# A change to a kernel

A Trainium2 kernel in raw Bass. Each change is traced through the code before it is run; then its result is given, and at the end why.

## The inputs

From the reference program:

~~~python
D_MODEL = 1024
BATCH = 1
SEQ = 256
DEPTH = 4
GRID_W = 64
CTX_LEN = 256
N_MIXERS = 3
N_A = (DEPTH + 2) // 3
N_B = (DEPTH + 1) // 3
N_C = DEPTH // 3
D_FF = 2816
FFN_CONV = 3
A_HEADS = 16
A_KV_HEADS = 4
A_HEAD_DIM = 64
A_WINDOW = 128
A_BLOCK = 128
ROPE_BASE = 10000.0
B_HEADS = 8
B_HEAD_DIM = 128
B_CONV = 3
B_CHUNK = 64
C_HEADS = 4
C_KEY_DIM = 128
C_VAL_DIM = 256
C_GATE_RANK = 16
C_GATE_TAU = 16.0
C_CHUNK = 64
NORM_EPS = 1e-5
DN_ALPHA = (2 * DEPTH) ** 0.25
DN_BETA = (8 * DEPTH) ** -0.25
kernel_name = 'hybrid_interleaved_swa_gdn_gla_prefix_dit'
~~~

The reference program's inputs, by name, type and shape:

~~~text
x: float32 [1, 256, 1024]
c: float32 [1, 1024]
ctx: float32 [1, 256, 1024]
c_ctx: float32 [1024]
ada_w: float32 [4, 1024, 6144]
ada_b: float32 [4, 6144]
ln_g: float32 [4, 2, 1024]
ln_b: float32 [4, 2, 1024]
ffn_w_up: float32 [4, 1024, 5632]
ffn_conv_w: float32 [4, 3, 2816]
ffn_conv_b: float32 [4, 2816]
ffn_w_down: float32 [4, 2816, 1024]
attn_w_qkv: float32 [2, 1024, 1536]
attn_sink: float32 [2, 16]
attn_w_o: float32 [2, 1024, 1024]
gdn_w_in: float32 [1, 1024, 4128]
gdn_conv_w: float32 [1, 3, 3072]
gdn_a_log: float32 [1, 2, 8]
gdn_dt_bias: float32 [1, 2, 8]
gdn_norm_w: float32 [1, 128]
gdn_w_o: float32 [1, 1024, 1024]
gla_w_in: float32 [1, 1024, 3104]
gla_w_gate2: float32 [1, 2, 16, 512]
gla_gate_b: float32 [1, 2, 512]
gla_norm_w: float32 [1, 256]
gla_w_o: float32 [1, 1024, 1024]
~~~

## The kernel

This version passes the check below. Parts that the changes do not touch are left out, as marked.

~~~python
from contextlib import ExitStack, contextmanager
import numpy as np
import concourse.bass as bass
from concourse import mybir
ALU = mybir.AluOpType
ACT = mybir.ActivationFunctionType
AX = mybir.AxisListType
F32 = mybir.dt.float32
F32R = mybir.dt.float32r
U8 = mybir.dt.uint8
P = 128
D = 1024
KT = D // P
CTX = 256
SEQ = 256
TOK = CTX + SEQ
TT = TOK // P
DEPTH = 4
LAYERS = 4
D_FF = 2816
FT = D_FF // P
EPS = 1e-5
ALPHA = (2 * DEPTH) ** 0.25
MOD = 6 * KT
UNIT = KT * 256
PIECE = UNIT // 4
ADA_N = 512
ADA_BLOCKS = 6 * D // ADA_N
ADA_UNITS = 2 * ADA_BLOCKS
ADA_FIRST = 2 * (2 * D // ADA_N)
ADA_SLOTS = 6
NEG = -1e30
A_HEADS, A_KV, A_HD = 16, 4, 64
A_Q = A_HEADS * A_HD
A_SCALE = A_HD ** -0.5
GRID_W = 64
B_HEADS, B_HD = 8, 128
B_TAIL = 4 * B_HEADS
C_HEADS, C_KD, C_VD, C_RANK, C_TAU = 4, 128, 256, 16, 16.0
C_TAIL = 2 * C_RANK
C_K = C_HEADS * C_KD
LEVELS = (1, 2, 4, 8, 16, 32, 64)
NL = len(LEVELS)
ADAB = lambda l, j: (l // 2) * P + (l % 2) * MOD + j
LNG = lambda l, w, t: 2 * P + (l * 2 + w) * KT + t
LNB = lambda l, w, t: 2 * P + 64 + (l * 2 + w) * KT + t
CONVW = lambda l, tap: 3 * P + (l * 3 + tap) * FT
CONVB = lambda l: 3 * P + DEPTH * 3 * FT + l * FT
CVEC = 3 * P + DEPTH * 4 * FT
GDNCW = lambda tap: 6 * P + tap * 24
GDNNW = 6 * P + 72
GLANW = 6 * P + 73
ROWT = 7
ROWS = (96, 96, 128, 128, 128, 112, 75)
STAT = ((4, 5), (0, 1))
K_ID, K_ONE, K_MEAN, K_TRI, K_TRIB, K_STR, K_STRB, K_ROT, K_AM = [P * i for i in range(9)]
K_COS = K_AM + 2 * P
K_SIN = K_COS + SEQ
K_COL = K_SIN + SEQ
K_SEL = K_COL + 4
K_N = K_SEL + 2
# ... lines 62 to 98 left out
    def __init__(self, eng, own, gate):
        self.eng, self.own, self.gate = eng, own, gate
        self.at, self.turn = {}, None
    def skip(self, sem, n=1):
        k = sem.name
        self.at[k] = self.at.get(k, 0) + n
    def next(self, sem, n=1):
        self.skip(sem, n)
        v = self.at[sem.name]
        return v if self.turn is None else v + self.turn[0] * self.turn[1][sem.name]
    def step(self):
        self.skip(self.own)
        return 1
    def count(self):
        return self.next(self.own, 0)
    def stand(self):
        if self.turn is not None:
            self.eng.sem_inc(self.gate, 1)
    @contextmanager
    def loop(self, n, per):
        per = {s.name: k for s, k in per.items()}
        before = dict(self.at)
        with self.eng.Fori(0, n) as i:
            self.turn = (i, per)
            yield i
            self.turn = None
        moved = {k: v - before.get(k, 0) for k, v in self.at.items() if v != before.get(k, 0)}
        assert moved == per, (self.own.name, moved, per)
        for k, v in per.items():
            self.at[k] += (n - 1) * v
def build(nc, a, out):
    with ExitStack() as ctx:
        top = [nc.sbuf_base + (-nc.sbuf_base) % 64]
        def sb(name, shape, dt=F32, at=None):
            size = int(np.prod(shape[1:])) * (1 if dt == U8 else 4)
            if at is None:
                at = top[0]
                top[0] += (size + 63) // 64 * 64
            assert at + size <= nc.sbuf_usable_end, (name, at + size)
            return nc.alloc_sbuf_tensor_at(name, shape, dt, offset=at)
        sem = lambda n: ctx.enter_context(nc.semaphore(n))
        banks = ctx.enter_context(nc.psum_tensor("bank", [P, 8, 512], F32))
        bank = [banks[:, i, :] for i in range(8)]
# ... lines 142 to 215 left out
        cF = sb("cF", [P, 2, TOK], at=LN0 + 2 * K4)
        cb = sb("cb", [P, 2, TOK], at=LN0 + 4 * K4)
# ... lines 218 to 222 left out
        cel = sb("cel", [P, C_HEADS, TT], at=LN0 + 6 * K4 + 1536)
# ... lines 224 to 313 left out
        cb_ready = sem("cumulated_copied")
        dx_ready = sem("exponents_ready")
        f_ready = sem("factors_ready")
        qf_ready = sem("factored_queries_ready")
        kf_ready = sem("factored_keys_ready")
        lv_ready = sem("level_product_ready")
        lv_used = sem("level_product_read")
        el_ready = sem("tile_decay_ready")
# ... lines 322 to 324 left out
        own = {e: sem(f"{e}_step") for e in ("sp", "act", "pe", "dve", "pool")}
# ... lines 326 to 342 left out
        KIND = ["attn", "gdn", "gla", "attn"]
# ... lines 344 to 357 left out
        def _(eng):
            sp = Engine(eng, own["sp"], gates["sp"])
            unit = [0]
            def load(src, ks=KT, shared=False):
                s = unit[0] % 2
                if unit[0] >= 2:
                    eng.wait_ge(w_split, sp.next(w_split, 3 if shared else 4))
                    sp.stand()
                    if shared:
                        eng.wait_ge(w_fourth, sp.next(w_fourth))
                        sp.stand()
                dst = w_raw[:, s, :].rearrange("p (k n) -> p k n", k=ks)
                eng.dma_start(dst, src).then_inc(w_loaded[s], 16)
                unit[0] += 1
            def load_ada(n):
                if n >= ADA_FIRST + 2:
                    eng.wait_ge(ada_done, sp.next(ada_done))
                src = ada_half(0, n % 2, slice(n // 2 * ADA_N, (n // 2 + 1) * ADA_N))
                eng.dma_start(k4(ada_w[:, n % 2, :]), src).then_inc(ada_loaded[n % 2], 16)
# ... lines 377 to 399 left out
            for l in range(LAYERS):
# ... lines 401 to 441 left out
                S = last(l)
# ... lines 443 to 463 left out
        def _(eng):
# ... lines 465 to 482 left out
            def new_x(l, w):
                for t in range(KT):
                    eng.wait_ge(uhi_ready, pool.next(uhi_ready))
                    T = toks(l)
                    eng.tensor_scalar(x[:, t, T], x[:, t, T], vec[:, LNG(l, w, t):LNG(l, w, t) + 1],
                                      vec[:, LNB(l, w, t):LNB(l, w, t) + 1], ALU.mult, ALU.add).then_inc(x_ready, 1)
            def delta_net():
                masks = [(K_TRI, K_STR), (K_TRIB, K_STRB)]
                wide = lambda k: con[:, k:k + P].unsqueeze(1).to_broadcast([P, 4, P])
                eng.wait_ge(sm_a, pool.next(sm_a, 6))
                for s in range(TT):
                    for hg in range(2):
                        if (s, hg) != (0, 0):
                            eng.wait_ge(s_done, pool.next(s_done, 2))
                        for d in range(2):
                            Dm, NLm = bt[d][0], bt[d][3]
                            eng.wait_ge(dt_ready, pool.next(dt_ready))
                            eng.tensor_tensor(NLm[:], Dm[:], wide(masks[d][1]), ALU.mult).then_inc(pds_ready, 1)
                        for d in range(2):
                            Dm, AT = bt[d][0], bt[d][2]
                            eng.tensor_tensor(AT[:], Dm[:], wide(masks[d][0]), ALU.mult).then_inc(pat_ready, 1)
                        for d in range(2):
                            tl = s if d == 0 else s ^ 1
                            E = bt[d][1]
                            eng.wait_ge(e_ready, pool.next(e_ready))
                            eng.tensor_tensor(E[:], E[:], bq[:, hg * 4:hg * 4 + 4, tl * P:(tl + 1) * P], ALU.mult).then_inc(qd_ready, 1)
                eng.wait_ge(s_done, pool.next(s_done, 2))
            def linear_attention():
                for d in range(2):
                    for n in range(C_HEADS * (NL + 2)):
# ... lines 513 to 522 left out
                        F = cF[:, n % 2, :]
# ... lines 524 to 557 left out
        def _(eng):
            act = Engine(eng, own["act"], gates["act"])
            def make_u(l_aff, w, l):
                S = toks(l)
                for t in range(KT):
# ... lines 563 to 571 left out
                    eng.wait_ge(act.own, act.count())
                    eng.activation(u_hi[:, t, S], u32[:, t % 2, S], ACT.Copy).then_inc(uhi_ready, 1)
            first_u = [0]
            def attention(l):
                slot, T = l // 3, toks(l)
                qts = range(T.start // P, TT)
                for n in range(5):
                    eng.wait_ge(w_done, act.next(w_done, 4))
                    for m in range(2):
                        b = bank[(n % 2) * 2 + m]
                        dst, S = (aq[:, 2 * n + m, T], T) if n < 4 else (ak[:, m, :], slice(0, TOK))
                        eng.activation(dst, b[:, S], ACT.Copy).then_inc(q_copied, 1)
                act.skip(w_done, 4)
                eng.wait_ge(rope_done, act.next(rope_done, 10))
# ... lines 586 to 593 left out
                for i in range(len(pairs) + 4):
                    if i < len(pairs):
                        NK = keys(pairs[i][1]) * P
                        es = ast[:, 2, i % 4, :]
                        eng.wait_ge(nm_ready, act.next(nm_ready))
                        eng.activation(es, es, ACT.Exp).then_inc(act.own, act.step())
                        for m in range(2):
                            ins = eng.activation(ap_[:, i % 3, m, 0:NK], bank[2 * (i % 2) + m][:, 0:NK], ACT.Exp, scale=A_SCALE,
                                                 bias=ast[:, 1, i % 4, m:m + 1], accum_out=ast[:, 3, i % 4, m:m + 1])
                        ins.then_inc(exp_done, 1)
                    if 0 <= i - 2 < len(pairs):
                        j = i - 2
                        NK = keys(pairs[j][1]) * P
                        if j >= 3:
                            eng.wait_ge(pv_done, pv0 + (j - 3) // 2 + 1)
                        eng.wait_ge(pt_ready, act.next(pt_ready))
                        eng.activation(apt[:, j % 3, :, 0:NK], banks[:, 4:6, 0:NK], ACT.Copy).then_inc(pts_ready, 1)
                    if i >= 5 and i % 2 == 1:
                        e = (i - 5) // 2
                        t, q = pairs[2 * e]
                        eng.wait_ge(pv_done, pv0 + e + 1)
                        eng.activation(u_hi[:, t, q * P:(q + 2) * P], bank[6][:, 0:256], ACT.Copy).then_inc(oh_ready, 1)
                act.skip(pv_done, len(pairs) // 2)
            def tail_hi():
                eng.wait_ge(tail_loaded, act.next(tail_loaded, 16))
                eng.activation(tw_hi[:], tw[:], ACT.Copy).then_inc(tail_h, 1)
            def delta_net():
                tail_hi()
                for n in range(13):
                    if n < 12:
# ... lines 624 to 626 left out
                        for m in range(2):
                            j = 2 * n + m
                            eng.activation(bc[:, m, :], bank[(n % 2) * 2 + m][:], ACT.Identity,
                                           scale=vec[:, GDNCW(1) + j:GDNCW(1) + j + 1]).then_inc(conv_c, 1)
                        for m in range(2):
                            j = 2 * n + m
# ... lines 633 to 643 left out
                    if n < 8:
                        eng.wait_ge(act.own, act.count())
                        for m in range(2):
                            j = 2 * n + m
# ... lines 648 to 652 left out
                eng.wait_ge(sm_a, act.next(sm_a))
                eng.activation(b_e[:], b_ax[:], ACT.Exp, scale=-1.0).then_inc(act.own, act.step())
                eng.activation(gdp[:, 0, :], gdp[:, 0, :], ACT.Exp).then_inc(act.own, act.step())
                eng.wait_ge(act.own, act.count())
                eng.activation(b_ln[:], b_e[:], ACT.Ln, bias=1.0).then_inc(act.own, act.step())
                eng.activation(b_beta[:], b_beta[:], ACT.Sigmoid).then_inc(sm_b, 1)
                eng.wait_ge(sm_a, act.next(sm_a, 2))
                eng.activation(b_negc[:], b_ngc[:], ACT.Exp, scale=-1.0).then_inc(act.own, act.step())
                eng.activation(b_kd[:], b_kd[:], ACT.Exp).then_inc(act.own, act.step())
                eng.activation(b_egl[:], bank[5][:, 64:128].rearrange("p (t h) -> p t h", t=TT), ACT.Exp).then_inc(sm_b, 1)
                def identities(d):
                    eye = ident.unsqueeze(1).to_broadcast([P, 4, P])
                    eng.activation(bt[d][4][:], eye, ACT.Copy).then_inc(act.own, act.step())
                    eng.activation(bt[d][5][:], eye, ACT.Copy).then_inc(eye_ready, 1)
                eng.wait_ge(sm_a, 6)
                for d in range(2):
                    identities(d)
                for s in range(TT):
                    for hg in range(2):
                        for d in range(2):
                            Dm, E, AT, NLm, Tm, TTm, Am = bt[d]
                            A_, B_, C_ = (bank[3 * d + k] for k in range(3))
                            if (s, hg) != (0, 0):
                                eng.wait_ge(s_done, act.next(s_done))
                            eng.wait_ge(d0_ready, act.next(d0_ready))
                            eng.activation(E[:].rearrange("p a b -> p (a b)"), A_[:], ACT.Exp).then_inc(e_ready, 1)
                            eng.wait_ge(dm_ready, act.next(dm_ready))
                            eng.activation(Dm[:], Dm[:], ACT.Exp).then_inc(dt_ready, 1)
                        for lv in range(1, NL):
                            for d in range(2):
                                eng.wait_ge(a_ready, act.next(a_ready))
                                eng.activation(bt[d][6][:].rearrange("p a b -> p (a b)"), bank[3 * d][:], ACT.Copy).then_inc(am_ready, 1)
                        for d in range(2):
                            if (s, hg) != (TT - 1, 1):
# ... lines 687 to 689 left out
            def linear_attention():
                eng.wait_ge(tail_loaded, act.next(tail_loaded, 16))
                eng.activation(tw_hi[:], ctw[:], ACT.Copy).then_inc(tail_h, 1)
                for n in range(8):
                    eng.wait_ge(w_done, act.next(w_done, 4))
# ... lines 695 to 704 left out
                for i in range(8):
                    r = clg[:, i % 3, :]
                    if i >= 3:
                        eng.wait_ge(la_ready, act.next(la_ready))
                    eng.wait_ge(lg_ready, act.next(lg_ready))
                    eng.activation(r, bank[i % 4][:], ACT.Abs).then_inc(act.own, act.step())
                    eng.wait_ge(act.own, act.count())
                    eng.activation(r, r, ACT.Exp, scale=-1.0).then_inc(act.own, act.step())
                    eng.wait_ge(act.own, act.count())
                    eng.activation(r, r, ACT.Ln, bias=1.0).then_inc(l1_ready, 1)
                eng.wait_ge(la_ready, act.next(la_ready, 3))
                for d in range(2):
                    for n in range(C_HEADS * (NL + 2)):
                        h, v = divmod(n, NL + 2)
                        B, F = cb[:, h % 2, :], cF[:, n % 2, :]
                        if v == 0:
                            eng.wait_ge(cum_ready, act.next(cum_ready))
                            if (d, h) > (0, 1):
                                eng.wait_ge(act.own, act.count())
                            eng.activation(B, bank[2 + h % 2][:], ACT.Copy, scale=1.0 / C_TAU).then_inc(cb_ready, 1)
                            eng.wait_ge(cb_ready, act.next(cb_ready))
                            end = B.rearrange("p (t n) -> p t n", t=TT)[:, :, (P - 1) * (1 - d)]
                            if h == 0 and d == 1:
                                eng.wait_ge(s_done, act.next(s_done, 2 * TT))
                                eng.wait_ge(st_upd, act.next(st_upd, 2 * TT))
                            eng.activation(cel[:, h, :], end, ACT.Exp).then_inc(el_ready, 1)
                        eng.wait_ge(dx_ready, act.next(dx_ready))
                        eng.activation(F, B if v == 0 else F, ACT.Exp).then_inc(f_ready, 1)
                        if v == 0:
                            eng.wait_ge(f_ready, act.next(f_ready))
                        else:
                            act.skip(f_ready)
                eng.wait_ge(s_done, act.next(s_done, 2 * TT))
                eng.wait_ge(st_upd, act.next(st_upd, 2 * TT))
            def head_finish(o, gate, heads, dim):
                for i in range(len(heads) + 2):
                    if 0 <= i - 1 < len(heads):
                        j = i - 1
                        if j >= 2:
                            eng.wait_ge(og_ready, act.next(og_ready))
                        eng.wait_ge(ss_ready, act.next(ss_ready))
                        eng.activation(sq[:, j % 2, :], bank[4 + j % 2][:], ACT.Sqrt, bias=con[:, K_COL + 2:K_COL + 3],
                                       scale=1.0 / dim).then_inc(rt_ready, 1)
                    if i < len(heads):
                        for m, t in enumerate(heads[i]):
                            eng.activation(sq[:, 2 + m, :], o[:, t, :], ACT.Square).then_inc(sq_ready, 1)
                    if i - 2 >= 0:
                        for t in heads[i - 2]:
                            eng.wait_ge(og2_ready, act.next(og2_ready))
                            eng.activation(u_hi[:, t, :], o[:, t, :], ACT.Copy).then_inc(oh_ready, 1)
                eng.wait_ge(og_ready, act.next(og_ready, 2))
            def load_ada(l, slot, c):
                eng.dma_start(k4(ada_w[:, slot, :]), ada_half(l, slot, bass.ds(c, ADA_N))).then_inc(ada_loaded[slot], 16)
            def norm_stats(l, w):
                S = toks(l)
                for t in range(KT):
                    eng.wait_ge(c_ready, act.next(c_ready))
                    if t >= 4:
                        eng.wait_ge(sq_used, act.next(sq_used))
                    eng.activation(sq[:, t % 4, S], x[:, t, S], ACT.Square).then_inc(sq_ready, 1)
                act.skip(sq_used, 3)
                eng.wait_ge(act.own, act.count())
                eng.activation(warm[:], con[:, K_COL:K_COL + 1], ACT.Sqrt).then_inc(act.own, act.step())
                eng.wait_ge(var_ready, act.next(var_ready))
                eng.activation(rstd[:, S], bank[STAT[w][1]][:, S], ACT.Sqrt, bias=con[:, K_COL:K_COL + 1]).then_inc(std_ready, 1)
# ... lines 770 to 775 left out
            for l in range(LAYERS):
                T = toks(l)
# ... lines 778 to 801 left out
                def up_pair(i, load):
# ... lines 803 to 806 left out
                    for m in range(2):
                        f = i * 2 + m
                        eng.activation(cv[:, m, T], bank[m][:, T], ACT.Identity,
                                       bias=vec[:, bass.ds(f + CONVB(l), 1)],
                                       scale=vec[:, bass.ds(f + CONVW(l, 1), 1)]).then_inc(conv_c, 1)
                    if load:
                        eng.wait_ge(ada_done, act.next(ada_done))
# ... lines 814 to 832 left out
                def g_hi(slot, gf, wait):
                    if wait:
                        eng.wait_ge(w_done, act.next(w_done, 2))
                        act.stand()
                    eng.activation(gs_hi[:, slot, T], gf, ACT.Copy).then_inc(gs_h, 1)
                eng.wait_ge(g_done, act.next(g_done, 2))
                act.skip(g_done, -2)
# ... lines 840 to 852 left out
        def _(eng):
            pe = Engine(eng, own["pe"], gates["pe"])
            ada_n = [0]
            def piece(q, shared):
                if shared and q == 3:
                    eng.wait_ge(w_fourth, pe.next(w_fourth))
                else:
                    eng.wait_ge(w_split, pe.next(w_split))
                pe.stand()
            def column_unit(hi, lo, banks, T, first=None, shared=False):
                for q in range(4):
                    piece(q, shared)
                    for k in (2 * q, 2 * q + 1):
                        if first:
                            first(k)
                        for m in range(2):
                            c = (k % 2) * 256 + m * P
                            for n, (w, v) in enumerate(((w_hi, lo), (w_lo, hi), (w_hi, hi))):
                                mm = eng.matmul(bank[banks[m]][:, T], w[:, q, c:c + P], v[:, k, T],
                                                start=(k == 0 and n == 0), stop=(k == KT - 1 and n == 2))
                    mm.then_inc(w_done, 1)
            def token_unit(banks):
                for q in range(4):
                    eng.wait_ge(w_split, pe.next(w_split))
                    for k in (2 * q, 2 * q + 1):
                        for t in range(TT):
                            c = (k % 2) * 256
                            for n, (w, v) in enumerate(((w_hi, u_lo), (w_lo, u_hi), (w_hi, u_hi))):
                                mm = eng.matmul(bank[banks[t]][:, 0:256], v[:, k, t * P:(t + 1) * P], w[:, q, c:c + 256],
                                                start=(k == 0 and n == 0), stop=(k == KT - 1 and n == 2))
                    mm.then_inc(w_done, 1)
            def attention(l):
                slot, T = l // 3, toks(l)
                qts = range(T.start // P, TT)
                def rotate(t, src):
                    if t >= 2:
                        eng.wait_ge(rot_used, pe.next(rot_used))
                    eng.matmul(bank[4 + t % 2][:, 0:SEQ], con[:, K_ROT:K_ROT + P], src, start=True, stop=True).then_inc(rot_ready, 1)
# ... lines 891 to 905 left out
                for i in range(len(pairs) + 4):
                    if i < len(pairs):
                        t, qt = pairs[i]
                        NK = keys(qt) * P
# ... lines 910 to 956 left out
            def tail_unit():
                eng.wait_ge(tail_ready, pe.next(tail_ready))
                for t in range(TT):
                    for k in range(KT):
                        for n, (w, v) in enumerate(((tw_hi, u_lo), (tw_lo, u_hi), (tw_hi, u_hi))):
                            mm = eng.matmul(bank[6][:, t * 32:(t + 1) * 32], v[:, k, t * P:(t + 1) * P], w[:, k, :],
                                            start=(k == 0 and n == 0), stop=(k == KT - 1 and n == 2))
                mm.then_inc(tail_done, 1)
            def head_finish(heads):
                for i, tiles in enumerate(heads):
                    if i >= 2:
                        eng.wait_ge(rt_ready, pe.next(rt_ready))
                    for m, t in enumerate(tiles):
                        eng.wait_ge(sq_ready, pe.next(sq_ready))
                        mm = eng.matmul(bank[4 + i % 2][:], ones, sq[:, 2 + m, :], start=(m == 0), stop=(m == len(tiles) - 1))
                    mm.then_inc(ss_ready, 1)
                eng.wait_ge(rt_ready, pe.next(rt_ready, 2))
            def linear_attention():
# ... lines 975 to 990 left out
                token_unit((4, 5, 6, 7))
                eng.wait_ge(v_ready, pe.next(v_ready, 8))
                eng.wait_ge(w2_loaded, pe.next(w2_loaded, 48))
                for i in range(8):
                    t, z = divmod(i, 2)
                    if i >= 4:
                        eng.wait_ge(la_ready, pe.next(la_ready))
                    eng.matmul(bank[i % 4][:], clow[:, t * P:(t + 1) * P], cw2[:, z * C_K:(z + 1) * C_K],
                               start=True, stop=True).then_inc(lg_ready, 1)
                eng.wait_ge(la_ready, pe.next(la_ready, 4))
                def cumulate(d, h):
                    k = (K_TRI, K_TRIB)[d]
                    if (d, h) > (0, 1):
                        eng.wait_ge(cb_ready, pe.next(cb_ready))
                    for t in range(TT):
                        mm = eng.matmul(bank[2 + h % 2][:, t * P:(t + 1) * P], cla[:, t, d * C_K + h * C_KD:d * C_K + (h + 1) * C_KD],
                                        con[:, k:k + P], start=True, stop=True)
                    mm.then_inc(cum_ready, 1)
                cumulate(0, 0)
                for d in range(2):
                    for n in range(C_HEADS * (NL + 2)):
                        h, v = divmod(n, NL + 2)
                        if v == 0 and (d, h) != (1, C_HEADS - 1):
                            cumulate(*((d, h + 1) if h + 1 < C_HEADS else (1, 0)))
                        if (d, n) >= (0, 2):
                            eng.wait_ge(lv_used, pe.next(lv_used))
                        eng.wait_ge(qf_ready, pe.next(qf_ready))
                        if v >= 2:
                            eng.wait_ge(kf_ready, pe.next(kf_ready))
                        for t in range(TT):
                            tk = slice(t * P, (t + 1) * P)
# ... lines 1022 to 1040 left out
                                o = bank[4 + hp][:, j * P:(j + 1) * P]
                                eng.matmul(o, cS[:, h, z * P:(z + 1) * P], cqe[:, h, tk], start=True, stop=False)
                                mm = eng.matmul(o, cvt[:, tl, h * C_VD + z * P:h * C_VD + (z + 1) * P], cAT[:, h, tk], start=False, stop=True)
                            mm.then_inc(od_ready, 1)
                            for j in range(2):
                                h = 2 * hp + j
                                mm = eng.matmul(bank[6 + hp][:, j * C_VD:(j + 1) * C_VD], ckl[:, h, tl, :], cvt[:, tl, h * C_VD:(h + 1) * C_VD],
                                                start=True, stop=True)
                            mm.then_inc(s_done, 1)
                eng.wait_ge(st_upd, pe.next(st_upd, 2))
                eng.wait_ge(bo_ready, pe.next(bo_ready, 2))
                eng.wait_ge(lv_used, pe.next(lv_used, 2))
                eng.wait_ge(cb_ready, pe.next(cb_ready, 2))
            def delta_net():
                for n in range(16 + 2):
                    if n < 16:
                        if 2 <= n < 14:
                            eng.wait_ge(conv_done, pe.next(conv_done, 2))
                        elif n >= 14:
                            eng.wait_ge(gate_done, pe.next(gate_done, 2))
                        column_unit(u_hi, u_lo, (0, 1) if n % 2 == 0 else (2, 3), slice(0, TOK), first=u_tile if n == 0 else None)
                    if 1 <= n <= 8:
                        for m in range(2):
                            if n >= 2:
                                eng.wait_ge(rt_ready, pe.next(rt_ready))
# ... lines 1066 to 1169 left out
            def ada_unit(h, ring, slot, loaded):
                eng.wait_ge(loaded, pe.next(loaded, 16))
                pe.stand()
                for j in range(4):
                    mm = eng.matmul(bank[7][32 * j:32 * j + 32, :], sT[:, 4 * h + j, :], ring[:, slot, j * ADA_N:(j + 1) * ADA_N],
                                    start=(h == 0), stop=(h == 1))
                mm.then_inc(ada_done, 1)
            def ada_turn(n, b=6):
                eng.wait_ge(ada_copied, pe.next(ada_copied))
                pe.stand()
                for m in range(4):
                    j = n * 4 + m
                    dst = bank[b][:, j * 2:j * 2 + 2] if isinstance(n, int) else bank[b][:, bass.ds(j * 2, 2)]
                    mm = eng.matmul(dst, arow[:, m * P:(m + 1) * P], con[:, K_SEL:K_SEL + 2], start=True, stop=True)
                mm.then_inc(ada_turned, 1)
            def mean_sum(l, w, t):
                eng.wait_ge(r_ready, pe.next(r_ready))
                S = toks(l)
                mm = eng.matmul(bank[STAT[w][0]][:, S], meanw, x[:, t, S], start=(t == 0), stop=(t == KT - 1))
                if t == KT - 1:
                    mm.then_inc(mean_ready, 1)
            def variance_sums(l, w):
                S = toks(l)
                var = bank[STAT[w][1]][:, S]
                for t in range(KT):
                    eng.wait_ge(sq_ready, pe.next(sq_ready))
                    mm = eng.matmul(var, meanw, sq[:, t % 4, S], start=(t == 0), stop=(t == KT - 1))
                    mm.then_inc(var_ready if t == KT - 1 else sq_used, 1)
            def u_tile(k):
                if k not in seen:
                    seen.add(k)
                    eng.wait_ge(u_ready, pe.next(u_ready))
            seen = set()
            eng.wait_ge(s_con, pe.next(s_con, 16 * 18))
            for t in range(ROWT):
                R = ROWS[t]
# ... lines 1206 to 1220 left out
            for l in range(LAYERS):
                T = toks(l)
# ... lines 1223 to 1248 left out
                def up_pair(i, first=None):
                    column_unit(u_hi, u_lo, (0, 1), T, first=first, shared=last(l) and first is None)
                    if more:
                        ada_turn(i)
                        ada_unit(0, ada_w, 0, ada_loaded[0])
                    eng.wait_ge(g_done, pe.next(g_done, 2))
                    pe.stand()
                    column_unit(u_hi, u_lo, (2, 3), T, shared=last(l))
                    if more:
                        ada_unit(1, ada_w, 1, ada_loaded[1])
                    eng.wait_ge(conv_done, pe.next(conv_done, 2))
                    pe.stand()
# ... lines 1261 to 1300 left out
        def _(eng):
            dve = Engine(eng, own["dve"], gates["dve"])
            def mod_add(l, j0, j1, src):
                b = vec[:, ADAB(l, j0):ADAB(l, j1)].unsqueeze(2).to_broadcast([P, j1 - j0, 2])
                return eng.tensor_tensor(mod[:, l, j0:j1], src.rearrange("p (j s) -> p j s", s=2), b, ALU.add)
            def modulation(l, parts=range(6), add=True):
                if add:
                    J = slice(parts[0] * KT, (parts[-1] + 1) * KT)
# ... lines 1309 to 1331 left out
            def u_low(l, t):
                S = toks(l)
                eng.wait_ge(uhi_ready, dve.next(uhi_ready))
                eng.tensor_tensor(u_lo[:, t, S], u32[:, t % 2, S], u_hi[:, t, S].bitcast(F32), ALU.subtract).then_inc(u_ready, 1)
            def residual(l, w, t, b):
                for s in seqs(l):
                    ins = eng.scalar_tensor_tensor(x[:, t, half(s)], bank[b][:, half(s)], gat[:, l, w, t, s:s + 1],
                                                   x[:, t, half(s)], ALU.mult, ALU.add)
                    if s == 1:
                        ins.then_inc(r_ready, 1)
            def ada_copy(first=False):
                eng.wait_ge(ada_done, dve.next(ada_done, 2))
                dve.stand()
                if not first:
                    eng.wait_ge(ada_turned, dve.next(ada_turned))
                    dve.stand()
                eng.tensor_copy(arow[:], bank[7][:]).then_inc(ada_copied, 1)
            def attention(l):
# ... lines 1350 to 1365 left out
                for i in range(len(pairs) + 5):
                    if i >= 6 and i % 2 == 0:
                        e = (i - 6) // 2
                        t, q = pairs[2 * e]
                        S = slice(q * P, (q + 2) * P)
# ... lines 1371 to 1382 left out
                    if 0 <= i - 1 < len(pairs):
                        j = i - 1
                        es, total, rec = (ast[:, k, j % 4, :] for k in (2, 3, 4))
                        NK = keys(pairs[j][1]) * P
# ... lines 1387 to 1405 left out
            def tail_low():
                eng.wait_ge(tail_h, dve.next(tail_h))
                eng.tensor_tensor(tw_lo[:], tw[:], tw_hi[:].bitcast(F32), ALU.subtract).then_inc(tail_ready, 1)
            def conv(cb, b, w0, w2, S):
                v3 = lambda t, lo, hi: t.rearrange("p (s n) -> p s n", s=2)[:, S[0]:S[-1] + 1, lo:hi]
                eng.scalar_tensor_tensor(v3(cb, 1, 256), v3(b, 0, 255), w0, v3(cb, 1, 256), ALU.mult, ALU.add).then_inc(dve.own, dve.step())
                eng.wait_ge(dve.own, dve.count())
                eng.scalar_tensor_tensor(v3(cb, 0, 255), v3(b, 1, 256), w2, v3(cb, 0, 255), ALU.mult, ALU.add).then_inc(conv_done, 1)
            def delta_net():
# ... lines 1415 to 1442 left out
                eng.memset(bS[:], 0.0).then_inc(dve.own, dve.step())
                eng.wait_ge(dve.own, dve.count())
                eng.scalar_tensor_tensor(b_ax[:], b_x[:], -1.0, b_x[:], ALU.mult, ALU.max).then_inc(sm_a, 1)
                eng.wait_ge(sm_b, dve.next(sm_b))
                eng.scalar_tensor_tensor(b_g[:], b_x[:], 0.0, b_ln[:], ALU.max, ALU.add).then_inc(dve.own, dve.step())
                eng.wait_ge(dve.own, dve.count())
                ea = gdp[:, 0, :].unsqueeze(1).to_broadcast([P, TT, H2])
                eng.tensor_tensor(b_g[:], b_g[:], ea, ALU.mult).then_inc(dve.own, dve.step())
                eng.wait_ge(dve.own, dve.count())
                eng.tensor_scalar(b_g[:], b_g[:], -1.0, None, ALU.mult).then_inc(sm_a, 1)
                eng.tensor_scalar(b_nbeta[:], b_beta[:], -1.0, None, ALU.mult).then_inc(dve.own, dve.step())
                eng.wait_ge(gc_ready, dve.next(gc_ready))
                v4 = lambda t: t.rearrange("p (t h) -> p t h", t=TT)
                eng.tensor_scalar(b_ngc[:], v4(bank[5][:, 0:64]), -1.0, None, ALU.mult).then_inc(dve.own, dve.step())
                eng.wait_ge(dve.own, dve.count())
                eng.tensor_tensor(b_kd[:], v4(bank[5][:, 64:128]), b_ngc[:], ALU.add).then_inc(sm_a, 1)
                eng.wait_ge(sm_b, dve.next(sm_b))
                eng.tensor_scalar(b_negc[:], b_negc[:], -1.0, None, ALU.mult).then_inc(sm_a, 3)
                dve.skip(sm_a, 6)
                for s in range(TT):
                    for hg in range(2):
# ... lines 1464 to 1493 left out
                        for d in range(2):
                            AT = bt[d][2]
# ... lines 1496 to 1547 left out
            def linear_attention():
                eng.memset(cw2[:], 0.0).then_inc(dve.own, dve.step())
                eng.memset(clow[32:33, :], 1.0).then_inc(w2_zero, 1)
                eng.wait_ge(tail_h, dve.next(tail_h))
                eng.tensor_tensor(tw_lo[:], ctw[:], tw_hi[:].bitcast(F32), ALU.subtract).then_inc(tail_ready, 1)
                eng.wait_ge(tail_done, dve.next(tail_done))
                eng.tensor_copy(clt[:], bank[6][:, 0:TT * C_TAIL]).then_inc(low_copied, 1)
# ... lines 1555 to 1561 left out
                        eng.tensor_copy(clow[0:C_TAIL, :], bank[7][0:C_TAIL, :]).then_inc(low_ready, 1)
                for i in range(8):
                    t, z = divmod(i, 2)
                    eng.wait_ge(l1_ready, dve.next(l1_ready))
                    eng.scalar_tensor_tensor(cla[:, t, z * C_K:(z + 1) * C_K], bank[i % 4][:], 0.0, clg[:, i % 3, :],
                                             ALU.min, ALU.subtract).then_inc(la_ready, 1)
                stages = C_HEADS * (NL + 2)
                for d in range(2):
                    eng.memset(cS[:], 0.0).then_inc(dve.own, dve.step())
                    for n in range(stages + 2):
                        if n < stages:
                            h, v = divmod(n, NL + 2)
                            B, F = cb[:, h % 2, :], cF[:, n % 2, :]
                            if (d, n) >= (0, 2):
                                eng.wait_ge(qf_ready, dve.next(qf_ready))
                                if (n - 2) % (NL + 2) >= 2:
                                    eng.wait_ge(kf_ready, dve.next(kf_ready))
                            if v == 0:
                                eng.wait_ge(cb_ready, dve.next(cb_ready))
                                eng.sem_inc(dx_ready, 1)
                            elif v == 1:
                                q = lambda t: t.rearrange("p (t n) -> p t n", t=TT)
                                c = (P - 1) * (1 - d)
                                eng.tensor_tensor(q(F), q(B)[:, :, c:c + 1].to_broadcast([P, TT, P]), q(B), ALU.subtract).then_inc(dx_ready, 1)
                            else:
                                b = LEVELS[NL + 1 - v]
                                part = lambda t, z: t.rearrange("p (n z b) -> p n z b", z=2, b=b)[:, :, z, :]
                                ref = part(B, 0)[:, :, b - 1:b] if d == 0 else part(B, 1)[:, :, 0:1]
                                ref = ref.to_broadcast([P, TOK // (2 * b), b])
                                eng.tensor_tensor(part(F, 1 - d), part(B, 1 - d), ref, ALU.subtract).then_inc(dve.own, dve.step())
                                eng.tensor_tensor(part(F, d), ref, part(B, d), ALU.subtract).then_inc(dx_ready, 1)
                        if n >= 2:
                            h, v = divmod(n - 2, NL + 2)
                            src = bank[n % 2][:].rearrange("p (t n) -> p t n", t=TT)
                            dst = cAT[:, h, :].rearrange("p (t n) -> p t n", t=TT)
                            eng.wait_ge(lv_ready, dve.next(lv_ready))
                            if v == 0:
                                ins = eng.tensor_tensor(dst, src, ident.unsqueeze(1).to_broadcast([P, TT, P]), ALU.mult)
                            elif v == 1:
                                ins = eng.tensor_copy(ckl[:, h], src)
                            else:
                                lv = NL + 1 - v
                                eng.wait_ge(lv_used, dve.next(lv_used, 0))
                                m = msk[:, (NL if d else 0) + lv, :].unsqueeze(1).to_broadcast([P, TT, P])
                                ins = eng.copy_predicated(dst, m, src)
                            ins.then_inc(lv_used, 1)
                            dve.skip(lv_used)
                    eng.wait_ge(el_ready, dve.next(el_ready, C_HEADS))
                    for s in range(TT):
                        tl = s if d == 0 else s ^ 1
                        for hp in range(2):
                            dst = co[:, 4 * hp:4 * hp + 4, tl * P:(tl + 1) * P]
                            src = bank[4 + hp][:].rearrange("p (a b) -> p a b", a=4)
                            eng.wait_ge(od_ready, dve.next(od_ready))
                            if d == 0:
                                eng.tensor_copy(dst, src).then_inc(bo_ready, 1)
                            else:
                                eng.tensor_tensor(dst, dst, src, ALU.add).then_inc(bo_ready, 1)
                            eng.wait_ge(s_done, dve.next(s_done))
                            for j in range(2):
# ... lines 1622 to 1626 left out
                    eng.wait_ge(st_upd, dve.next(st_upd, 0))
                eng.wait_ge(qf_ready, dve.next(qf_ready, 2))
                eng.wait_ge(kf_ready, dve.next(kf_ready, 2))
                eng.wait_ge(bo_ready, dve.next(bo_ready, 16))
            def head_finish(o, gate, heads, nw):
                for i in range(len(heads) + 1):
                    if i < len(heads):
                        r = sq[:, i % 2, :]
                        eng.wait_ge(rt_ready, dve.next(rt_ready))
                        eng.reciprocal(r, r).then_inc(dve.own, dve.step())
                        eng.wait_ge(dve.own, dve.count())
                        for m, t in enumerate(heads[i]):
                            ins = eng.scalar_tensor_tensor(o[:, t, :], o[:, t, :], vec[:, nw + m:nw + m + 1], r, ALU.mult, ALU.mult)
                            if m == len(heads[i]) - 1:
                                ins.then_inc(og_ready, 1)
                        eng.wait_ge(og_ready, dve.next(og_ready))
                        for m, t in enumerate(heads[i]):
                            eng.tensor_tensor(o[:, t, :], o[:, t, :], gate[:, t, :], ALU.mult).then_inc(og2_ready, 1)
                    if i >= 1:
                        for t in heads[i - 1]:
                            eng.wait_ge(oh_ready, dve.next(oh_ready))
                            eng.tensor_tensor(u_lo[:, t, :], o[:, t, :], u_hi[:, t, :].bitcast(F32), ALU.subtract).then_inc(o_ready, 1)
            def fourth(s):
                eng.wait_ge(w_done, dve.next(w_done, 4))
                dve.stand()
                eng.wait_ge(w_loaded[s], dve.next(w_loaded[s], 16))
                dve.stand()
                src = w_raw[:, s, 3 * PIECE:]
                eng.tensor_scalar(w_hi[:, 3, :], src, 1.0, 0.0, ALU.mult, ALU.add).then_inc(dve.own, dve.step())
                eng.wait_ge(dve.own, dve.count())
                dve.stand()
                eng.tensor_tensor(w_lo[:, 3, :], src, w_hi[:, 3, :].bitcast(F32), ALU.subtract).then_inc(w_fourth, 1)
            def norm(l, w, final=False):
                S = toks(l)
                mean = bank[STAT[w][0]][:, S]
                eng.wait_ge(mean_ready, dve.next(mean_ready))
                for t in range(KT):
                    eng.tensor_tensor(x[:, t, S], x[:, t, S], mean, ALU.subtract).then_inc(c_ready, 1)
                eng.wait_ge(std_ready, dve.next(std_ready))
                eng.reciprocal(rstd[:, S], rstd[:, S]).then_inc(dve.own, dve.step())
                eng.wait_ge(dve.own, dve.count())
                for t in range(KT + 1):
                    if t < KT:
# ... lines 1670 to 1696 left out
            for l in range(LAYERS):
                T = toks(l)
# ... lines 1699 to 1718 left out
                U = unit_of_up
# ... lines 1720 to 1726 left out
                with dve.loop(FT // 2, per) as i:
                    if not more:
                        fourth((U + 1) % 2)
                    for m in range(2):
# ... lines 1731 to 1734 left out
                        S = seqs(l)
                        v3 = lambda t, lo, hi: t.rearrange("p (s n) -> p s n", s=2)[:, S[0]:S[-1] + 1, lo:hi]
                        eng.scalar_tensor_tensor(v3(cv[:, m, :], 1, 256), v3(bank[m][:], 0, 255), w0,
                                                          v3(cv[:, m, :], 1, 256), ALU.mult, ALU.add).then_inc(dve.own, dve.step())
                        eng.wait_ge(dve.own, dve.count())
                        dve.stand()
                        eng.scalar_tensor_tensor(v3(cv[:, m, :], 0, 255), v3(bank[m][:], 1, 256), w2,
# ... lines 1742 to 1760 left out
                def g_lo(slot, gf):
                    eng.wait_ge(gs_h, dve.next(gs_h))
                    dve.stand()
                    eng.tensor_tensor(gs_lo[:, slot, T], gf, gs_hi[:, slot, T].bitcast(F32), ALU.subtract).then_inc(gs_ready, 1)
# ... lines 1765 to 1785 left out
            S = slice(CTX, TOK)
# ... lines 1787 to 1795 left out
INPUTS = ("x", "c", "ctx", "c_ctx", "ada_w", "ada_b", "ln_g", "ln_b", "ffn_w_up", "ffn_conv_w", "ffn_conv_b",
          "ffn_w_down", "attn_w_qkv", "attn_sink", "attn_w_o", "gdn_w_in", "gdn_conv_w", "gdn_a_log", "gdn_dt_bias",
          "gdn_norm_w", "gdn_w_o", "gla_w_in", "gla_w_gate2", "gla_gate_b", "gla_norm_w", "gla_w_o")
def kernel(**inputs):
# ... lines 1800 to 1804 left out
    for name in INPUTS + ("consts", "masks"):
        v = np.ascontiguousarray({"consts": consts, "masks": masks}.get(name) if name in ("consts", "masks") else inputs[name])
        arrays[f"in_{name}"] = v
        aps[name] = nc.dram_tensor(f"in_{name}", v.shape, mybir.dt.from_np(v.dtype), kind="ExternalInput").ap()
    out = nc.dram_tensor("out_x", (1, SEQ, D), F32, kind="ExternalOutput").ap()
# ... lines 1810 to 1813 left out
~~~

## The check

Each version is built for the chip and then run in the instruction-level simulator with its race detector on. The run must end, and the outputs must be finite and agree with the reference within bounds. A version can fail by a data race, a semaphore race, a deadlock, NaN or inf, wrong values, a read of memory that it has not written, or a refusal by the build. The simulator fills memory that was never written with NaN and refuses most reads of bytes that still belong to an earlier tile.

## Change 1, to the kernel above

~~~diff
--- before.py
+++ after.py
@@ -716,24 +716,23 @@
                 for d in range(2):
                     for n in range(C_HEADS * (NL + 2)):
                         h, v = divmod(n, NL + 2)
-                        B, F = cb[:, h % 2, :], cF[:, n % 2, :]
+                        B, F = bank[2 + h % 2][:], cF[:, n % 2, :]
+                        eng.wait_ge(dx_ready, act.next(dx_ready))
                         if v == 0:
                             eng.wait_ge(cum_ready, act.next(cum_ready))
-                            if (d, h) > (0, 1):
-                                eng.wait_ge(act.own, act.count())
-                            eng.activation(B, bank[2 + h % 2][:], ACT.Copy, scale=1.0 / C_TAU).then_inc(cb_ready, 1)
-                            eng.wait_ge(cb_ready, act.next(cb_ready))
+                            eng.activation(cb[:, h % 2, :], B, ACT.Copy).then_inc(cb_ready, 1)
+                            eng.activation(F, B, ACT.Exp, scale=1.0 / C_TAU).then_inc(f_ready, 1)
                             end = B.rearrange("p (t n) -> p t n", t=TT)[:, :, (P - 1) * (1 - d)]
                             if h == 0 and d == 1:
                                 eng.wait_ge(s_done, act.next(s_done, 2 * TT))
                                 eng.wait_ge(st_upd, act.next(st_upd, 2 * TT))
-                            eng.activation(cel[:, h, :], end, ACT.Exp).then_inc(el_ready, 1)
-                        eng.wait_ge(dx_ready, act.next(dx_ready))
-                        eng.activation(F, B if v == 0 else F, ACT.Exp).then_inc(f_ready, 1)
-                        if v == 0:
-                            eng.wait_ge(f_ready, act.next(f_ready))
+                            eng.activation(cel[:, h, :], end, ACT.Exp, scale=1.0 / C_TAU).then_inc(el_ready, 1)
+                        elif v == 1:
+                            eng.activation(F, F, ACT.Exp, scale=1.0 / C_TAU).then_inc(f_ready, 1)
                         else:
-                            act.skip(f_ready)
+                            part = lambda z: F.rearrange("p (n z b) -> p n z b", z=2, b=LEVELS[NL + 1 - v])[:, :, z, :]
+                            eng.activation(part(1 - d), part(1 - d), ACT.Exp, scale=1.0 / C_TAU)
+                            eng.activation(part(d), part(d), ACT.Exp, scale=-1.0 / C_TAU).then_inc(f_ready, 1)
                 eng.wait_ge(s_done, act.next(s_done, 2 * TT))
                 eng.wait_ge(st_upd, act.next(st_upd, 2 * TT))
             def head_finish(o, gate, heads, dim):
@@ -1000,8 +999,6 @@
                 eng.wait_ge(la_ready, pe.next(la_ready, 4))
                 def cumulate(d, h):
                     k = (K_TRI, K_TRIB)[d]
-                    if (d, h) > (0, 1):
-                        eng.wait_ge(cb_ready, pe.next(cb_ready))
                     for t in range(TT):
                         mm = eng.matmul(bank[2 + h % 2][:, t * P:(t + 1) * P], cla[:, t, d * C_K + h * C_KD:d * C_K + (h + 1) * C_KD],
                                         con[:, k:k + P], start=True, stop=True)
@@ -1050,7 +1047,6 @@
                 eng.wait_ge(st_upd, pe.next(st_upd, 2))
                 eng.wait_ge(bo_ready, pe.next(bo_ready, 2))
                 eng.wait_ge(lv_used, pe.next(lv_used, 2))
-                eng.wait_ge(cb_ready, pe.next(cb_ready, 2))
             def delta_net():
                 for n in range(16 + 2):
                     if n < 16:
@@ -1571,25 +1567,26 @@
                     for n in range(stages + 2):
                         if n < stages:
                             h, v = divmod(n, NL + 2)
-                            B, F = cb[:, h % 2, :], cF[:, n % 2, :]
+                            B, F = bank[2 + h % 2][:], cF[:, n % 2, :]
+                            R = cb[:, h % 2, :]
                             if (d, n) >= (0, 2):
                                 eng.wait_ge(qf_ready, dve.next(qf_ready))
                                 if (n - 2) % (NL + 2) >= 2:
                                     eng.wait_ge(kf_ready, dve.next(kf_ready))
                             if v == 0:
-                                eng.wait_ge(cb_ready, dve.next(cb_ready))
                                 eng.sem_inc(dx_ready, 1)
                             elif v == 1:
+                                eng.wait_ge(cb_ready, dve.next(cb_ready))
+                                eng.wait_ge(el_ready, dve.next(el_ready))
                                 q = lambda t: t.rearrange("p (t n) -> p t n", t=TT)
                                 c = (P - 1) * (1 - d)
-                                eng.tensor_tensor(q(F), q(B)[:, :, c:c + 1].to_broadcast([P, TT, P]), q(B), ALU.subtract).then_inc(dx_ready, 1)
+                                eng.tensor_tensor(q(F), q(R)[:, :, c:c + 1].to_broadcast([P, TT, P]), q(B), ALU.subtract).then_inc(dx_ready, 1)
                             else:
                                 b = LEVELS[NL + 1 - v]
-                                part = lambda t, z: t.rearrange("p (n z b) -> p n z b", z=2, b=b)[:, :, z, :]
-                                ref = part(B, 0)[:, :, b - 1:b] if d == 0 else part(B, 1)[:, :, 0:1]
-                                ref = ref.to_broadcast([P, TOK // (2 * b), b])
-                                eng.tensor_tensor(part(F, 1 - d), part(B, 1 - d), ref, ALU.subtract).then_inc(dve.own, dve.step())
-                                eng.tensor_tensor(part(F, d), ref, part(B, d), ALU.subtract).then_inc(dx_ready, 1)
+                                pair = lambda t: t.rearrange("p (n m) -> p n m", m=2 * b)
+                                r = b - 1 + d
+                                eng.tensor_tensor(pair(F), pair(B), pair(R)[:, :, r:r + 1].to_broadcast([P, TOK // (2 * b), 2 * b]),
+                                                  ALU.subtract).then_inc(dx_ready, 1)
                         if n >= 2:
                             h, v = divmod(n - 2, NL + 2)
                             src = bank[n % 2][:].rearrange("p (t n) -> p t n", t=TT)
@@ -1606,7 +1603,6 @@
                                 ins = eng.copy_predicated(dst, m, src)
                             ins.then_inc(lv_used, 1)
                             dve.skip(lv_used)
-                    eng.wait_ge(el_ready, dve.next(el_ready, C_HEADS))
                     for s in range(TT):
                         tl = s if d == 0 else s ^ 1
                         for hp in range(2):
~~~

### Trace

**Step 1, the hunks.**
- ACT, `linear_attention`: `B` becomes `bank[2 + h % 2][:]`. The `dx_ready` wait moves ahead of everything in the stage. `cb` receives an unscaled copy, and the scale 1/C_TAU moves into each Exp. Level stages use two half-width Exps with opposite signs. Waits on `act.own`, `cb_ready` and `f_ready` go.
- PE, `cumulate`: the `cb_ready` wait before writing bank 2 or 3 goes.
- PE, tail: `wait_ge(cb_ready, pe.next(cb_ready, 2))` goes.
- DVE: `B` is the bank and `R` is `cb`. The `cb_ready` wait moves from v == 0 to v == 1, joined by `el_ready`. The two level subtractions become one, without a `dve.own` step.
- DVE: the `el_ready` wait for C_HEADS after the stages goes.

**Step 2, arithmetic.** NL = 7, so there are nine stages per head and 36 per direction.
- v=0: before, exp(B/tau) from scaled `cb`; now the same from the bank with `scale=1.0 / C_TAU`.
- v=1: exp((end − B)/tau), unchanged.
- v=2: b = 64, pairs of 128. `r = b - 1 + d` is 63 for d=0 (last of half 0) and 64 for d=1 (first of half 1), matching the old `ref`. The subtraction gives B − ref. Half 1−d takes +1/tau and half d takes −1/tau, which restores ref − B.
- v=8: b = 1, 256 pairs, r = 0 or 1; the halves have shape [128, 256, 1].

The values agree.

**Step 3, operand rules.** Each DVE subtraction has one PSUM input (`B`) and one SBUF input (`R`). The Trainium skill's PSUM page allows at most one PSUM tensor input on VectorE, so this is legal. ACT reads PSUM fp32, also legal. `R` is written by `eng.activation(cb[:, h % 2, :], B, ACT.Copy).then_inc(cb_ready, 1)`, and DVE waits for that at v=1 before the first read.

**Step 4, do ACT and DVE read one bank together?** ACT reads bank 2 three times at n=0; the last read increments `el_ready`. DVE waits for `el_ready` at n=1 before its first read of the bank. ACT is strict FIFO, so the earlier two reads are done. At n=9 ACT moves to bank 3; DVE's n=8 subtraction is on bank 2. `el_ready` is consumed once per head, four per direction, equal to the removed wait.

**Step 5, can PE overwrite a bank still being read?** At (d=0, n=9), PE issues `cumulate(0, 2)` into bank 2, used by head 0. PE has passed `qf_ready` for n=8. If that follows `f_ready` of n=8, which follows `dx_ready` of n=8, DVE's last read of bank 2 is over. The Pool wait lies in left-out lines. At n=27, `cumulate(1, 0)` writes bank 2 after `qf_ready` of n=26, the last stage of head 2. The order therefore stands on ACT's `dx_ready` wait really meaning that the stage's subtraction finished. That needs testing.

**Step 6, what increments `dx_ready`?** Two kinds of instruction do so: the DVE subtractions with `.then_inc(dx_ready, 1)`, at completion, and `eng.sem_inc(dx_ready, 1)` at v=0. The Trainium skill's PSUM page says that a semaphore op executes on the sequencer, which waits only for earlier instructions to be dispatched. It warns that such an increment can fire while the preceding engine work is in flight.

Before the change, at n=9 DVE first met `eng.wait_ge(cb_ready, dve.next(cb_ready))`. ACT's copy for head 1 came after ACT's wait on `dx_ready` for n=8. So `cb_ready` could not arrive before the n=8 subtraction had completed, and the `sem_inc` was held behind it.

**Step 7, the same place after the change.** DVE's stream around n=8 and n=9:
- n=8: waits `qf_ready` and `kf_ready` of n=6, then issues the subtraction that takes `dx_ready` from 8 to 9.
- n=8, second part: waits `lv_ready` of stage 6, and `wait_ge(lv_used, dve.next(lv_used, 0))`, which covers stage 5's product, issued in trip 7 before the subtraction. Then `copy_predicated` for stage 6.
- n=9: waits `qf_ready` and `kf_ready` of stage 7, then `eng.sem_inc(dx_ready, 1)`.

Does any of these imply that the n=8 subtraction finished? `qf_ready` and `kf_ready` of stage 7 rest on stage 7's exponents, `lv_ready` of stage 6 on PE's products, `lv_used` on an older copy. None does. The subtraction, and even the `copy_predicated` behind it, may still be in DVE's queue when the sequencer reaches the `sem_inc`.

**Step 8, consequence.** With `dx_ready` at 8, the `sem_inc` meant as the tenth can make it 9. ACT at n=8 waits for 9 and goes on: the Exps read and overwrite `cF[:, 0, :]` while DVE is writing it. A wait for one event can be met by another's increment. The same opening occurs at n=9, 18 and 27 of both directions, six places. At d=1, n=0 it is shut: `eng.wait_ge(st_upd, dve.next(st_upd, 0))` waits on later DVE work.

Typical timing hides it, since the stage 7 factors on Pool probably take longer than one subtraction; an ordering check does not depend on that.

**Step 9, remaining places.** Deadlock: at n=0 DVE signals at once, ACT has `cum_ready` from `cumulate(0, 0)`, and `el_ready` then releases DVE at n=1. At d=1, n=0 ACT's `st_upd` wait is met by work DVE did before entering that direction. No cycle appears. `cb[:, h % 2]` is rewritten two heads later, with ample waits between. The entry use of banks 2 and 3 is covered by PE's `la_ready` waits. The two half Exps touch disjoint columns; the second carries the increment and completes after the first.

**Step 10, weighing.** Values, operands, banks and progress hold. The one fault found is the unguarded `sem_inc` on `dx_ready` after moving the `cb_ready` wait: it shares a counter with an unfinished subtraction. A data race on `cF`, or on banks 2 and 3 through step 5, would follow from it, so the semaphore ambiguity comes first. Doubt remains whether the check treats that increment as ordered behind DVE's queue. The forecast is a semaphore race.

Verdict before the run: it fails with a semaphore race (chance of passing: 37 in 100).

### Result

The version failed with a semaphore race.

~~~text
SemaphoreRace: DVE (I-18017) increments semaphore 198:exponents_ready from 9 to 10 and is not ordered after Activation (I-4073)'s wait for it >= 9, which can be met by DVE (I-18011) (incremented it to 9) and also by this update: on hardware the wait may pass after either.
~~~

## Trying a fix

Steps 6 to 8 found this fault. DVE I-18011 is the subtraction of n=8, taking exponents_ready to 9; I-18017 is the sem_inc of n=9; Activation I-4073 waits for 9. The repair must order every sem_inc behind the subtractions already counted, before ACT can use it.

~~~diff
--- before.py
+++ after.py
@@ -1575,4 +1575,6 @@
                                     eng.wait_ge(kf_ready, dve.next(kf_ready))
                             if v == 0:
+                                if (d, n) > (0, 0):
+                                    eng.wait_ge(dx_ready, d * stages + n)
                                 eng.sem_inc(dx_ready, 1)
                             elif v == 1:
~~~

Each stage adds one to dx_ready, so d * stages + n counts all earlier stages: 9 at the failing place, 36 at the second direction's start. The wait uses only DVE work already issued, so it cannot deadlock. It also completes the bank and cF ordering of step 5. The remaining risk is a hidden fault in left-out Pool lines or after the removed ACT and PE waits; the printed orderings argue against one. Chance of passing: 85 in 100.

The patched version passed the check.

The run confirms that ordering DVE's `sem_inc` behind the counted increments is enough for the check; the patched version was not run on a chip. The patch cures the fault. The try's "must" is too strict: a `sem_inc` ordered behind ACT's wait itself would be safe as well, as it was before the change. The new wait stands at seven places: six need it, and at (1, 0) the `st_upd` wait already gave the order. It gives up DVE's running ahead of its last subtraction at a head's start. The bank ordering still rests on Pool lines left out.

## Why change 1 failed

The Trainium skill's PSUM page gives the deciding rule: a semaphore op runs on the sequencer, which waits only for earlier instructions to be dispatched.

In the passing kernel the `sem_inc` stood behind `eng.wait_ge(cb_ready, dve.next(cb_ready))`. ACT's copy for head 1 came after its n=8 `dx_ready` wait, so the subtraction had finished.

A chip can be harmed: ACT could exponentiate `cF` while DVE still writes it. How often this would happen was not measured.

The trace in hindsight. Steps 6 to 8 decided it and hold. Recounted: nine stages per head, six exposed places, and `cumulate(0, 2)` and `cumulate(1, 0)` both into bank 2. The result settles step 10's doubt: the check does not order that increment behind DVE's queue. The possible race on `cF` or on banks 2 and 3 followed from the same increment; the patched version keeps the increment, but DVE first waits for the stages already counted. The Pool increments of `qf_ready` and `kf_ready` in steps 5 and 7, the `lv_ready` increment in step 7, and the `st_upd` increment in step 8, rest on left-out lines.

To carry over. When a wait is moved away from in front of a bare `sem_inc`, check whether another wait still proves that the increments which a pending wait on that semaphore counts have completed, or that this wait has already passed, because a sequencer increment follows dispatch and not completion.
